# A change to a kernel

A Trainium2 kernel in Tile. Each change is traced through the code before it is run; then its result is given, and at the end why.

## The inputs

From the reference program:

~~~python
D_MODEL = 1024
BATCH = 1
SEQ = 512
DEPTH = 2
GRID_W = 64
CTX_LEN = 256
D_MIX = D_MODEL
D_RWKV = D_MIX // 4
RWKV_HEAD_DIM = 64
RWKV_HEADS = D_RWKV // RWKV_HEAD_DIM
DECAY_LORA = 64
ICL_LORA = 64
D_CONV = D_MIX // 4
CONV_WIDTH = 3
D_ATTN = D_MIX // 2
DIFF_HEAD_DIM = 64
DIFF_V_DIM = 2 * DIFF_HEAD_DIM
DIFF_HEADS = D_ATTN // DIFF_V_DIM
Q_BLOCK = 128
ROPE_THETA = 10000.0
ROPE_AXIS_DIM = DIFF_HEAD_DIM // 2
NORM_EPS = 1e-6
RWKV_GN_EPS = 64e-5
IN_SPLITS = (D_RWKV, D_RWKV, D_RWKV, DECAY_LORA, DECAY_LORA, ICL_LORA, ICL_LORA, D_RWKV,
             D_CONV, D_CONV, D_CONV, D_CONV,
             D_ATTN, D_ATTN, D_ATTN, D_ATTN)
D_IN = 4 * D_RWKV + 2 * DECAY_LORA + 2 * ICL_LORA + 4 * D_CONV + 4 * D_ATTN
CHUNK = 64
N_LEFT_CHUNKS = 8
BAND = (N_LEFT_CHUNKS + 1) * CHUNK
HEAD_DIM = 64
N_HEADS_A = 8
N_HEADS_B = 8
A_W = N_HEADS_A * HEAD_DIM
B_W = N_HEADS_B * HEAD_DIM
MIX_W = A_W + B_W
REL_CLIP = 256
LRU_WIDTH = D_MODEL
LRU_BLOCKS = 4
CONV_WIDTH_2 = 4
def setup_inputs(seed=0):
    out = dict(first_inputs(seed))
    for name, value in second_inputs(seed + 1).items():
        if name != "x":
            out[name + "_2"] = value
    return out
def setup_inputs(seed=0):
    import zlib
    import numpy as np
    out = dict(_drawn_inputs(seed))
    spreads = {}
    factors = {'rwkv_w_up': 5.761,
     'rwkv_ln_g': 3.906,
     'rwkv_ln_b': 30.235,
     'diff_subln_g': 2.734,
     'rg_b_a_2': 58.555,
     'rg_b_i_2': 27.394}
    for name, (base, spread) in spreads.items():
        noise = np.random.default_rng([zlib.crc32(name.encode()), seed]).standard_normal(out[name].shape)
        drawn = base * np.exp(spread * noise) if base else spread * noise
        out[name] = __import__('jax').numpy.asarray(drawn.astype(out[name].dtype))
    for name, factor in factors.items():
        out[name] = (out[name] * factor).astype(out[name].dtype)
    return out
~~~

## The kernel

This version passes the check below. Parts that the changes do not touch are left out, as marked.

~~~python
import math
from contextlib import ExitStack
import numpy as np
import concourse.bass as bass
import concourse.tile as tile
from concourse import mybir
F32 = mybir.dt.float32
F32R = mybir.dt.float32r
AF = mybir.ActivationFunctionType
ALU = mybir.AluOpType
AX = mybir.AxisListType
PSUM = bass.MemoryType.PSUM
DRAM = bass.MemoryType.DRAM
P = 128
D = 1024
KC = 8
TL = 512
TC = 256
T = TL + TC
DEPTH = 2
DFF = 2816
NF = DFF // P
EPS = 1e-6
GN_EPS = 64e-5
def _cols(v):
    v = np.asarray(v, np.float32)
    return v.reshape(v.shape[:-1] + (v.shape[-1] // P, P))
class Pack:
    def __init__(self):
        self.parts, self.off, self.n = [], {}, 0
    def add(self, name, arr):
        arr = np.ascontiguousarray(np.asarray(arr, np.float32))
        assert arr.shape[0] == P and arr.ndim == 2, (name, arr.shape)
        self.off[name] = (self.n, arr.shape[1])
        self.parts.append(arr)
        self.n += arr.shape[1]
    def array(self):
        return np.ascontiguousarray(np.concatenate(self.parts, axis=1))
def rope_tables():
    rows = TL // 64
    row = np.repeat(np.arange(rows, dtype=np.float32), 64)
    col = np.tile(np.arange(64, dtype=np.float32), rows)
# ... lines 43 to 53 left out
def const_pack():
# ... lines 55 to 58 left out
    same = (i[:, None] // 64) == (i[None, :] // 64)
# ... lines 60 to 74 left out
    k.add("db", ((i % 64) // 16)[:, None] == np.arange(4)[None, :])
    tt = np.arange(512)
    k.add("rs0", np.broadcast_to((tt % 64 != 0).astype(np.float32), (P, 512)))
    k.add("rs1", np.broadcast_to((tt % 64 != 63).astype(np.float32), (P, 512)))
    even = (i < 64).astype(np.float32)[:, None]
    k.add("even", even)
    k.add("odd", 1.0 - even)
    cos, sin = rope_tables()
    k.add("cos", cos)
    k.add("sin", sin)
    return k
def param_pack(a):
    k = Pack()
# ... lines 88 to 107 left out
def _wt(w, nk=8):
    K, N = w.shape
    return np.ascontiguousarray(w.reshape(K // (P * nk), nk, P, N // P, P).transpose(3, 0, 2, 1, 4))
# ... lines 111 to 125 left out
    rb = np.pad(a["attn_rel_bias_2"][0], ((0, 0), (127, 127)), mode="edge")
# ... lines 127 to 139 left out
POFF = None
def _offsets():
    z = lambda *s: np.zeros(s, np.float32)
    dummy = dict(norm_pre_g=z(2, D), norm_post_g=z(2, D), mod_b=z(2, 3 * D), rwkv_w0=z(2, 2, 256), rwkv_a0=z(2, 2, 256),
                 rwkv_k_k=z(2, 256), rwkv_k_a=z(2, 256), rwkv_ln_g=z(2, 256), rwkv_ln_b=z(2, 256), rwkv_r_k=z(2, 4, 64),
                 conv_w=z(2, 3, 256), diff_subln_g=z(2, P), diff_lambda=z(2, 4, 64), norm_mix_pre_2=z(2, D),
                 norm_mix_post_2=z(2, D), norm_ffn_pre_2=z(2, D), norm_ffn_post_2=z(2, D), rg_conv_w_2=z(1, 4, 1, D),
                 rg_conv_b_2=z(1, D), rg_lambda_2=z(1, D), rg_b_a_2=z(1, 4, 256), rg_b_i_2=z(1, 4, 256))
    return param_pack(dummy).off, const_pack().off
class Kern:
    def __init__(self, es, tc, ins, out, dbg=None, upto=99):
        self.es, self.tc, self.nc = es, tc, tc.nc
        self.i, self.out, self.dbg_aps, self.upto = ins, out, dbg or {}, upto
        self.poff, self.coff = _offsets()
        self.uid = 0
        self.rb = 1
        self.nax = 3
    def dbg(self, name, ap):
        if name in self.dbg_aps:
            self.nc.sync.dma_start(out=self.dbg_aps[name], in_=ap)
    def pool(self, name, side=None, space=None, es=None):
        self.uid += 1
        kw = dict(name=f"{name}{self.uid}", bufs=1, reuse_waits="tile")
        if side is not None:
            kw["side"] = side
        if space is not None:
            kw["space"] = space
        return (es or self.es).enter_context(self.tc.tile_pool(**kw))
    def t(self, pool, shape, tag, bufs=1, dt=F32):
        self.uid += 1
        return pool.tile(list(shape), dt, tag=tag, name=f"{tag}_{self.uid}", bufs=bufs)
    def setup(self):
        nc = self.nc
        self.cp = self.pool("const")
        self.wp = self.pool("wts")
        n = sum(w for _, w in self.poff.values())
        self.par = self.t(self.cp, [P, n], "par")
        n = sum(w for _, w in self.coff.values())
        self.con = self.t(self.cp, [P, n], "con")
        self.cct = self.t(self.cp, [P, KC, 2], "cct")
        nc.sync.dma_start(out=self.cct, in_=self.i["cc"])
        nc.sync.dma_start(out=self.par, in_=self.i["params"])
    def pc(self, name, j=0, n=1):
        o, w = self.poff[name]
        return self.par[:, o + j:o + j + n]
    def c(self, name):
        o, w = self.coff[name]
        return self.con[:, o:o + w]
    def load_w(self, src, nk=8, ncol=P, gain=None, bufs=(3, 2)):
        nc = self.nc
        raw = self.t(self.wp, [P, nk, ncol], "wraw", bufs[0])
        nc.sync.dma_start(out=raw, in_=src)
        hi = self.t(self.wp, [P, nk, ncol], "whi", bufs[1], F32R)
        lo = self.t(self.wp, [P, nk, ncol], "wlo", bufs[1], F32R)
        nc.scalar.copy(out=hi, in_=raw)
        nc.vector.tensor_tensor(out=lo, in0=raw, in1=hi.bitcast(F32), op=ALU.subtract)
        return hi, lo
    def split(self, hi, lo, src):
        self.nc.scalar.copy(out=hi, in_=src)
        self.nc.vector.tensor_tensor(out=lo, in0=src, in1=hi.bitcast(F32), op=ALU.subtract)
    def gemm(self, ps, wl, mov, total=None):
        nc = self.nc
        tot = sum(nk for _, _, nk in wl)
        kc = 0
        for hi, lo, nk in wl:
            for k in range(nk):
                for (w, sel) in ((hi, 0), (hi, 1), (lo, 0)):
                    for pp, mv in zip(ps, mov):
                        nc.tensor.matmul(pp, lhsT=w[:, k, :], rhs=mv(kc)[sel], start=(kc == 0 and w is hi and sel == 0),
                                         stop=(kc == tot - 1 and w is lo))
                kc += 1
    def rsqrt(self, pool, v, eps, n, tag="rsq", bufs=1, mk=None):
        nc = self.nc
        mk = mk or (lambda s: self.t(pool, [P, n], tag + s, bufs))
        ve, y, tm = mk("v"), mk("y"), mk("t")
        nc.vector.tensor_scalar(out=ve, in0=v, scalar1=float(eps), scalar2=None, op0=ALU.add)
        nc.scalar.activation(y, ve, AF.Ln)
        nc.scalar.activation(y, y, AF.Exp, scale=-0.5)
        nc.vector.tensor_tensor(out=tm, in0=y, in1=y, op=ALU.mult)
        nc.vector.scalar_tensor_tensor(out=tm, in0=tm, scalar=-0.5, in1=ve, op0=ALU.mult, op1=ALU.mult)
        nc.vector.scalar_tensor_tensor(out=y, in0=tm, scalar=1.5, in1=y, op0=ALU.add, op1=ALU.mult)
        return y
    def rw_alloc(self, l, es):
        nc = self.nc
        rp = self.rp = self.pool("rw", es=es)
        R = self.R = {}
        for n in ("r", "k", "v", "m0", "m1", "ks"):
            R[n] = self.t(rp, [P, 2, T], n)
        R["lw"] = self.t(rp, [P, T], "lw")
        R["la"] = self.t(rp, [P, T], "la")
        R["wup"] = self.t(rp, [P, 2, 256], "wup")
        nc.sync.dma_start(out=R["wup"], in_=self.i["wup"][l])
        ev, od = self.c("even"), self.c("odd")
        q = R["coef"] = self.t(rp, [P, 24], "coef")
        nc.vector.tensor_scalar(out=q[:, 0:4], in0=self.pc(f"rwkv_w0{l}", 0, 4), scalar1=0.5, scalar2=None, op0=ALU.mult)
        nc.vector.tensor_scalar(out=q[:, 4:8], in0=self.pc(f"rwkv_a0{l}", 0, 4), scalar1=0.5, scalar2=None, op0=ALU.mult)
        kk, ka = self.pc(f"rwkv_k_k{l}", 0, 2), self.pc(f"rwkv_k_a{l}", 0, 2)
        nc.vector.tensor_scalar(out=q[:, 8:10], in0=kk, scalar1=od, scalar2=ev, op0=ALU.mult, op1=ALU.add)
        nc.vector.tensor_scalar(out=q[:, 10:12], in0=kk, scalar1=ev, scalar2=od, op0=ALU.mult, op1=ALU.add)
        nc.vector.tensor_scalar(out=q[:, 12:14], in0=ka, scalar1=0.5, scalar2=None, op0=ALU.mult)
        nc.vector.tensor_scalar(out=q[:, 14:16], in0=ka, scalar1=-0.5, scalar2=1.0, op0=ALU.mult, op1=ALU.add)
        hf = self.t(rp, [P, 4], "hf")
        nc.vector.tensor_scalar(out=hf[:, 0:1], in0=od, scalar1=-0.5, scalar2=None, op0=ALU.mult)
        nc.vector.tensor_scalar(out=hf[:, 1:2], in0=ev, scalar1=-0.5, scalar2=None, op0=ALU.mult)
        R["hf"] = hf
        for s0, m_oth, hcol in ((16, ev, 0), (20, od, 1)):
            for dst, src in ((s0, 12), (s0 + 2, 14)):
                nc.vector.tensor_scalar(out=q[:, dst:dst + 2], in0=q[:, src:src + 2], scalar1=m_oth, scalar2=hf[:, hcol:hcol + 1],
                                        op0=ALU.mult, op1=ALU.add)
        R["D"], R["DT"], R["X"] = [], [], []
        for i in range(self.rb):
            dd = self.t(rp, [P, 8, 64], f"D{i}")
            dt = self.t(rp, [P, 8, 64], f"DT{i}")
            xx = self.t(rp, [64, 2, 16, 16], f"X{i}")
            nc.gpsimd.memset(dd, 0.0)
            nc.gpsimd.memset(dt, 0.0)
            nc.gpsimd.memset(xx, 0.0)
            for j in range(16):
                nc.gpsimd.memset(xx[:, 0, j, j:j + 1], 1.0)
            R["D"].append(dd)
            R["DT"].append(dt)
            R["X"].append(xx)
        R["state"] = [None, None]
        R["n"] = 0
        R["ys"] = None
    def rw_keys(self, l):
        nc, R, rp = self.nc, self.R, self.rp
        q = R["coef"]
        for hp in range(2):
            for a, b in ((0, 512), (512, T)):
                n = b - a
                sq = self.t(rp, [P, 512], "tmp", 4)
                nc.scalar.activation(sq[:, :n], R["k"][:, hp, a:b], AF.Square, scale=self.pc(f"rwkv_k_k{l}", hp))
                ps = self.t(self.pa, [P, 512], "ax", self.nax)
                nc.tensor.matmul(ps[:, :n], lhsT=self.c("bd"), rhs=sq[:, :n], start=True, stop=True)
                ss = self.t(rp, [P, 512], "tmp", 4)
                nc.vector.tensor_scalar(out=ss[:, :n], in0=ps[:, :n], scalar1=1e-24, scalar2=None, op0=ALU.max)
                nc.scalar.activation(ss[:, :n], ss[:, :n], AF.Ln)
                for j in (0, 1):
                    rn = self.t(rp, [P, 512], "tmp", 4)
                    nc.scalar.activation(rn[:, :n], ss[:, :n], AF.Exp, scale=R["hf"][:, j:j + 1])
                    nc.vector.scalar_tensor_tensor(out=R[f"m{j}"][:, hp, a:b], in0=R["k"][:, hp, a:b],
                                                   scalar=q[:, 8 + 2 * j + hp:9 + 2 * j + hp], in1=rn[:, :n], op0=ALU.mult, op1=ALU.mult)
    def rw_vt(self, tb):
        nc, R, rp = self.nc, self.R, self.rp
        ident = self.c("ident")
        ps = self.t(self.pa, [P, 8, 64], "ax", self.nax)
        vt = self.t(rp, [P, 8, 64], "vt", self.rb)
        for c in range(4):
            for hp in range(2):
                for e in range(2):
                    h = slice(e * 64, e * 64 + 64)
                    nc.tensor.matmul(ps[h, c * 2 + hp, :], lhsT=R["v"][h, hp, tb * 256 + c * 64:tb * 256 + c * 64 + 64], rhs=ident[h, h],
                                     start=True, stop=True)
        nc.scalar.copy(out=vt, in_=ps)
        return vt
    def rw_stage(self, l, d, st, with_y):
        nc, R, rp, pa = self.nc, self.R, self.rp, self.pa
        q = R["coef"]
        tb = st if (d == 0 or st == 0) else 3 - st
        sl = slice(tb * 256, tb * 256 + 256)
        dh = slice(d * 64, d * 64 + 64)
        par = R["n"] % self.rb
        if with_y and R["ys"] is None:
            R["ys"] = self.t(rp, [P, 2, T], "k")
        R["n"] += 1
        tmp = lambda: self.t(rp, [P, 512], "tmp", 4)
        v3 = lambda ap: ap.rearrange("p (a b) -> p a b", a=2)
        outs = []
        for j, src in ((0, "lw"), (1, "la")):
            ps = self.t(pa, [P, 512], "ax", self.nax)
            th = tmp()
            for hp in range(2):
                nc.tensor.matmul(ps[:, hp * 256:hp * 256 + 256], lhsT=R["wup"][dh, j, hp * 128:hp * 128 + 128], rhs=R[src][dh, sl],
                                 start=True, stop=True)
                nc.scalar.activation(th[:, hp * 256:hp * 256 + 256], ps[:, hp * 256:hp * 256 + 256], AF.Tanh, scale=0.5,
                                     bias=q[:, 4 * j + 2 * d + hp:4 * j + 2 * d + hp + 1])
            outs.append(th)
        th, ta = outs
        nc.vector.tensor_scalar(out=th, in0=th, scalar1=1.0, scalar2=-0.5 * math.exp(-0.5), op0=ALU.add, op1=ALU.mult)
        cum = tmp()
        rv = slice(None) if d == 0 else slice(None, None, -1)
        nc.vector.tensor_tensor_scan(out=cum[:, rv], data0=self.c(f"rs{d}")[:, rv], data1=th[:, rv], initial=0.0, op0=ALU.mult, op1=ALU.add)
        pp = self.t(rp, [P, 8, 65], "pp", self.rb)
        pi = self.t(rp, [P, 8, 64], "pi", self.rb)
        cu = cum.rearrange("p (a b) -> p a b", b=64)
        if d == 0:
            pc, pv, edge, last = pp[:, :, 1:65], pp[:, :, 0:64], pp[:, :, 0:1], pp[:, :, 64:65]
        else:
            pc, pv, edge, last = pp[:, :, 0:64], pp[:, :, 1:65], pp[:, :, 64:65], pp[:, :, 0:1]
        nc.gpsimd.memset(edge, 1.0)
        nc.scalar.activation(pc, cu, AF.Exp)
        nc.scalar.activation(pi, cu, AF.Exp, scale=-1.0)
        plast = self.t(rp, [P, 8], "plast", 2)
        nc.vector.tensor_copy(out=plast, in_=last.rearrange("p a b -> p (a b)"))
        G = self.t(rp, [P, 8, 2, 64], "G", self.rb)
        AR = self.t(rp, [P, 8, 2, 64], "AR", self.rb)
        first = (d == 0) if st == 0 else (st == 1)
        for j in range(2):
            f = tmp()
            for hp in range(2):
                nc.vector.tensor_scalar(out=f[:, hp * 256:hp * 256 + 256], in0=ta[:, hp * 256:hp * 256 + 256],
                                        scalar1=q[:, 16 + 4 * j + hp:17 + 4 * j + hp], scalar2=q[:, 18 + 4 * j + hp:19 + 4 * j + hp],
                                        op0=ALU.mult, op1=ALU.add)
            nc.vector.tensor_tensor(out=v3(f), in0=v3(f), in1=R[f"m{j}"][:, :, sl], op=ALU.mult)
            nc.vector.tensor_tensor(out=G[:, :, j, :], in0=f.rearrange("p (a b) -> p a b", b=64), in1=pi, op=ALU.mult)
            if with_y:
                h = slice(0, 64) if j == 0 else slice(64, 128)
                if first:
                    nc.scalar.copy(out=R["ks"][h, :, sl], in_=v3(f)[h])
                else:
                    nc.vector.tensor_tensor(out=R["ks"][h, :, sl], in0=R["ks"][h, :, sl], in1=v3(f)[h], op=ALU.add)
        m4 = lambda n, h: R[n][h, :, sl].rearrange("p a (c s) -> p a c s", s=64)
        p4 = lambda ap: ap.rearrange("p (a c) s -> p a c s", a=2)
        for e in range(2):
            h = slice(e * 64, e * 64 + 64)
            nc.vector.tensor_tensor(out=p4(AR[h, :, 0, :]), in0=m4(f"m{1 - e}", h), in1=p4(pv[h]), op=ALU.mult)
        if with_y:
            nc.vector.tensor_tensor(out=p4(AR[:, :, 1, :]), in0=m4("r", slice(0, P)), in1=p4(pc), op=ALU.mult)
        AS = self.t(rp, [P, 4, 2, 2, 128], "AS", self.rb)
        msk = self.con[:, self.coff[f"ms{d}"][0]:self.coff[f"ms{d}"][0] + 128]
        nn = 128 if with_y else 64
        for cc in range(2):
            for e in range(2):
                h = slice(e * 64, e * 64 + 64)
                ps = self.t(pa, [P, 2, 2, 128], "ax", self.nax)
                for c in range(2):
                    for hp in range(2):
                        u = hp * 4 + cc * 2 + c
                        nc.tensor.matmul(ps[:, c, hp, 0:nn], lhsT=G[h, u, :, :], rhs=AR[h, u, 0:nn // 64, :], start=True, stop=True)
                nc.vector.tensor_tensor(out=AS[:, cc * 2:cc * 2 + 2, :, e, 0:nn].rearrange("p a b n -> p (a b) n"),
                                        in0=ps[:, :, :, 0:nn].rearrange("p a b n -> p (a b) n"),
                                        in1=msk[:, 0:nn].unsqueeze(1).broadcast_to([P, 4, nn]), op=ALU.mult)
        GT = self.t(rp, [P, 4, 2, 128], "GT", self.rb)
        for cc in range(2):
            ps = self.t(pa, [P, 2, 2, 128], "ax", self.nax)
            for c in range(2):
                for hp in range(2):
                    nc.tensor.matmul(ps[:, c, hp, :], lhsT=G[:, hp * 4 + cc * 2 + c, :, :], rhs=self.c("ident"), start=True, stop=True)
            nc.scalar.copy(out=GT[:, cc * 2:cc * 2 + 2, :, :], in_=ps)
        self.uid += 1
        scr = self.dp.tile([64, 256], F32, tag="scr", name=f"scr{self.uid}", bufs=4)
# ... lines 382 to 386 left out
        S = self.t(rp, [64, 16, 16], "S", self.rb)
        nc.sync.dma_start(out=S, in_=scr.rearrange("u (s t) -> u s t", t=16))
        X = R["X"][par]
# ... lines 390 to 397 left out
        nc.scalar.copy(out=X[:, 1, :, :], in_=X[:, 0, :, :].rearrange("p i j -> p j i"))
        scr2 = self.dp.tile([64, 2, 256], F32, tag="scr2", name=f"scrb{self.uid}", bufs=4)
# ... lines 400 to 407 left out
        W = self.t(rp, [P, 8, 64], "W", self.rb)
        ps = self.t(pa, [P, 8, 64], "ax", self.nax)
        for c in range(4):
            for hp in range(2):
                for e in range(2):
                    h = slice(64 - e * 64, 128 - e * 64)
                    nc.tensor.matmul(ps[h, c * 2 + hp, :], lhsT=AS[h, c, hp, e, 0:64], rhs=Dm[h, c * 2 + hp, :], start=True, stop=True)
        nc.vector.tensor_tensor(out=W, in0=ps, in1=self.c(f"mo{1 - d}").unsqueeze(1).broadcast_to([P, 8, 64]), op=ALU.mult)
        cur = DT
        for it in range(3):
            ps = self.t(pa, [P, 8, 64], "ax", self.nax)
            nx = self.t(rp, [P, 8, 64], "TT" if it == 2 else "Yn", self.rb if it == 2 else 2)
            for u in range(8):
                for e in range(2):
                    h = slice(e * 64, e * 64 + 64)
                    nc.tensor.matmul(ps[h, u, :], lhsT=W[h, u, :], rhs=cur[h, u, :], start=True, stop=True)
            nc.vector.tensor_tensor(out=nx, in0=ps, in1=DT, op=ALU.add)
            cur = nx
        TT = cur
        UV = self.t(rp, [P, 4, 2, 2, 64], "UV", self.rb)
        vt = self.rw_vt(tb)
        for e in range(2):
            h = slice(e * 64, e * 64 + 64)
            nc.scalar.copy(out=UV[h, :, :, e, :].rearrange("p c a n -> p (c a) n"), in_=vt[h])
        yp = self.t(pa, [P, 2, 4, 64], "yp", 1) if with_y else None
        for c in (range(4) if d == 0 else range(3, -1, -1)):
            S0 = R["state"][d]
# ... lines 435 to 465 left out
            if with_y:
                for hp in range(2):
                    for e in range(2):
                        h = slice(e * 64, e * 64 + 64)
                        nc.tensor.matmul(yp[h, hp, c, :], lhsT=UV[:, c, hp, e, :], rhs=AS[:, c, hp, e, 64:128], start=True, stop=S0 is None)
                        if S0 is not None:
                            nc.tensor.matmul(yp[h, hp, c, :], lhsT=S0[h, hp, :], rhs=AR[h, hp * 4 + c, 1, :], start=False, stop=True)
        if with_y:
            y3 = yp.rearrange("p a c s -> p a (c s)")
            if first:
                nc.scalar.copy(out=R["ys"][:, :, sl], in_=y3)
            else:
                nc.vector.tensor_tensor(out=R["ys"][:, :, sl], in0=R["ys"][:, :, sl], in1=y3, op=ALU.add)
    def rw_readout(self, l, tb, zsrc, dst):
        nc, R, rp, pa = self.nc, self.R, self.rp, self.pa
        sl = slice(tb * 256, tb * 256 + 256)
        tmp = lambda: self.t(rp, [P, 512], "tmp", 4)
        v3 = lambda ap: ap.rearrange("p (a b) -> p a b", a=2)
        ax = lambda: self.t(pa, [P, 512], "ax", self.nax)
        ps = ax()
        yc = tmp()
        for hp in range(2):
            nc.tensor.matmul(ps[:, hp * 256:hp * 256 + 256], lhsT=self.c("cen"), rhs=R["ys"][:, hp, sl], start=True, stop=True)
        nc.scalar.copy(out=yc, in_=ps)
        sq = tmp()
        nc.scalar.activation(sq, ps, AF.Square, scale=0.125)
        ps = ax()
        nc.tensor.matmul(ps, lhsT=self.c("bd"), rhs=sq, start=True, stop=True)
        rs = self.rsqrt(rp, ps, GN_EPS, 512, mk=lambda s: tmp())
        nc.vector.tensor_tensor(out=yc, in0=yc, in1=rs, op=ALU.mult)
        bp = tmp()
        for hp in range(2):
            s = slice(hp * 256, hp * 256 + 256)
            nc.vector.tensor_scalar(out=yc[:, s], in0=yc[:, s], scalar1=self.pc(f"rwkv_ln_g{l}", hp), scalar2=self.pc(f"rwkv_ln_b{l}", hp),
                                    op0=ALU.mult, op1=ALU.add)
            nc.vector.scalar_tensor_tensor(out=bp[:, s], in0=R["ks"][:, hp, sl], scalar=self.pc(f"rwkv_r_k{l}", hp), in1=R["r"][:, hp, sl],
                                           op0=ALU.mult, op1=ALU.mult)
        ps = ax()
        nc.tensor.matmul(ps, lhsT=self.c("bd"), rhs=bp, start=True, stop=True)
        bo = tmp()
        nc.vector.tensor_tensor(out=v3(bo), in0=v3(ps), in1=R["v"][:, :, sl], op=ALU.mult)
        nc.vector.tensor_tensor(out=yc, in0=yc, in1=bo, op=ALU.add)
        z = tmp()
        col = slice(512, 768) if tb == 0 else slice(tb * 256 - 256, tb * 256)
        for hp in range(2):
            nc.sync.dma_start(out=z[:, hp * 256:hp * 256 + 256], in_=zsrc[hp][:, col])
        nc.vector.tensor_tensor(out=yc, in0=yc, in1=z, op=ALU.mult)
        for hp in range(2):
            nc.sync.dma_start(out=dst[hp][:, col], in_=yc[:, hp * 256:hp * 256 + 256])
    def mod_setup(self):
        nc = self.nc
        sc = self.t(self.cp, [P, KC, 2], "silc")
        nc.scalar.activation(sc, self.cct, AF.Tanh, scale=0.5)
        nc.vector.scalar_tensor_tensor(out=sc.rearrange("p a b -> p (a b)"), in0=sc.rearrange("p a b -> p (a b)"), scalar=1.0,
                                       in1=self.cct.rearrange("p a b -> p (a b)"), op0=ALU.add, op1=ALU.mult)
        nc.vector.tensor_scalar(out=sc, in0=sc, scalar1=0.5, scalar2=None, op0=ALU.mult)
        self.c4 = self.t(self.cp, [P, KC, 4], "c4", 1, F32R)
        nc.scalar.copy(out=self.c4[:, :, 0:2], in_=sc)
        nc.vector.tensor_tensor(out=self.c4[:, :, 2:4], in0=sc, in1=self.c4[:, :, 0:2].bitcast(F32), op=ALU.subtract)
        self.mod = [self.t(self.cp, [P, 24, 2], f"mod{l}") for l in range(2)]
    def mod_block(self, l, nb):
        nc = self.nc
        ps = self.t(self.pm, [P, 512], "mm", self.nmm)
# ... lines 529 to 531 left out
                kc = pcx * 2 + k
                nc.tensor.matmul(ps[0:4, :], lhsT=self.c4[:, kc, :], rhs=hi[:, k, :], start=kc == 0, stop=False)
                nc.tensor.matmul(ps[0:4, :], lhsT=self.c4[:, kc, :], rhs=lo[:, k, :], start=False, stop=kc == 7)
        row = self.t(self.cp, [4, 512], "modrow", 1)
        nc.scalar.copy(out=row, in_=ps[0:4, :])
        pt = self.t(self.pm, [P, 4, 2], "mm", self.nmm)
        for c in range(4):
            nc.tensor.matmul(pt[:, c, :], lhsT=row[:, c * 128:c * 128 + 128], rhs=self.c("sel4")[0:4, :], start=True, stop=True)
        nc.vector.tensor_tensor(out=self.mod[l][:, nb * 4:nb * 4 + 4, :], in0=pt,
                                in1=self.pc(f"mod_b{l}", nb * 4, 4).unsqueeze(2).broadcast_to([P, 4, 2]), op=ALU.add)
    def prenorm_mod(self, l, x, hp_):
        nc = self.nc
# ... lines 544 to 553 left out
        rs = [self.rsqrt(tp, v[g][:, 0:s.stop - s.start], EPS, s.stop - s.start, tag=f"pn{g}") for s, g in grp]
        G = self.t(tp, [P, KC, 2], "G1")
# ... lines 556 to 564 left out
        return hi, lo
    def proj(self, w, lat=True, ctx=True):
        hi, lo = self.h
        wh, wl = self.load_w(w)
        ps, mv = [], []
        out = [None, None]
        for g, (on, s) in enumerate(((lat, slice(0, 512)), (ctx, slice(512, 768)))):
            if on:
                t = self.t(self.pm, [P, 512], "mm", self.nmm)[:, 0:s.stop - s.start]
                out[g] = t
                ps.append(t)
                mv.append(lambda kc, s=s: (hi[:, kc, s], lo[:, kc, s]))
        self.gemm(ps, [(wh, wl, 8)], mv)
        return out
    def silu2(self, dst, ps, pool):
        nc = self.nc
        n = ps.shape[-1]
        th = self.t(pool, [P, 512], "sth", 1)[:, 0:n]
        nc.scalar.activation(th, ps, AF.Tanh, scale=0.5)
        nc.vector.scalar_tensor_tensor(out=dst, in0=th, scalar=1.0, in1=ps, op0=ALU.add, op1=ALU.mult)
    def layer(self, l):
        nc, tc = self.nc, self.tc
        last = l == DEPTH - 1
        W = self.i["win"][l]
        dt = lambda nm, n=T: self.dp.tile([P, n], F32, tag=f"{nm}_{l}", name=f"{nm}_{l}", bufs=1)
        D_ = dict()
        for n in ("zr0", "zr1", "yr0", "yr1", "yc0", "yc1"):
            D_[n] = dt(n)
        for h in range(4):
            for n in ("q", "k", "z"):
                D_[f"{n}{h}"] = dt(f"{n}{h}")
        for b in range(6):
            D_[f"v{b}"] = dt(f"v{b}", 512)
        self.D_ = D_
        ctxo = not last
        with ExitStack() as es:
# ... lines 601 to 621 left out
            else:
                self.xs = self.dp.tile([P, KC, TL], F32, tag="xs", name="xs", bufs=1)
                nc.sync.dma_start(out=self.xs, in_=self.x[:, :, 0:512])
                self.xes.close()
            st = self.pool("st", es=es)
            ST = lambda: self.t(st, [P, T], "st", 3)
            self.rw_alloc(l, es)
            R = self.R
            def rput(dst, ps):
                nc.scalar.copy(out=dst[:, 256:768], in_=ps[0]) if ps[0] is not None else None
                if ps[1] is not None:
                    nc.vector.tensor_copy(out=dst[:, 0:256], in_=ps[1])
            for hp in range(2):
                rput(R["k"][:, hp, :], self.proj(W[2 + hp]))
            self.rw_keys(l)
            for hp in range(2):
                rput(R["v"][:, hp, :], self.proj(W[4 + hp]))
            ps = self.proj(W[6])
            nc.scalar.activation(R["lw"][:, 256:768], ps[0], AF.Tanh)
            nc.scalar.activation(R["lw"][:, 0:256], ps[1], AF.Tanh)
            rput(R["la"], self.proj(W[7]))
            for hp in range(2):
                rput(R["r"][:, hp, :], self.proj(W[hp], ctx=ctxo))
            for hp in range(2):
                ps = self.proj(W[8 + hp], ctx=ctxo)
                s = ST()
                self.silu2(s[:, 0:512], ps[0], st)
                n = 512
                if ctxo:
                    self.silu2(s[:, 512:768], ps[1], st)
                    n = T
                nc.gpsimd.tensor_scalar(out=s[:, 0:n], in0=s[:, 0:n], scalar1=0.5, scalar2=None, op0=ALU.mult)
                nc.sync.dma_start(out=D_[f"zr{hp}"][:, 0:n], in_=s[:, 0:n])
            for stg in range(3):
                for d in range(2):
                    self.rw_stage(l, d, stg, with_y=ctxo or stg > 0)
            for tb in range(0 if ctxo else 1, 3):
                self.rw_readout(l, tb, (D_["zr0"], D_["zr1"]), (D_["yr0"], D_["yr1"]))
            seqs = ((0, 512, 0), (512, 768, 1)) if ctxo else ((0, 512, 0),)
            for j in range(2):
                pc_ = self.proj(W[12 + j], ctx=ctxo)
                u = ST()
                for a, b, g in seqs:
                    nc.scalar.copy(out=u[:, a:b], in_=pc_[g])
                ph = self.proj(W[14 + j], ctx=ctxo)
                for a, b, g in seqs:
                    nc.vector.tensor_tensor(out=u[:, a:b], in0=ph[g], in1=u[:, a:b], op=ALU.mult)
# ... lines 669 to 735 left out
    def attn_phase(self, l, es):
        nc = self.nc
        last = l == DEPTH - 1
        D_ = self.D_
        lam0 = 0.8 - 0.6 * math.exp(-0.3 * l)
        yp = self.pool("yhl", es=es)
        self.yh = [(self.t(yp, [P, T], f"yhi{c}", 1, F32R), self.t(yp, [P, T], f"ylo{c}", 1, F32R)) for c in range(8)]
        n = TL if last else T
        with ExitStack() as e2:
# ... lines 745 to 747 left out
            AXT = lambda: self.t(pa, [P, 512], "ax", 4)
# ... lines 749 to 753 left out
            ex = self.t(ap, [P, 2], "ex")
            nc.scalar.activation(ex, pl[:, 0:2], AF.Exp)
            nlam = self.t(ap, [P, 1], "nlam")
            nc.vector.tensor_tensor(out=nlam, in0=ex[:, 1:2], in1=ex[:, 0:1], op=ALU.subtract)
            nc.vector.tensor_scalar(out=nlam, in0=nlam, scalar1=-lam0, scalar2=None, op0=ALU.add)
            sg = self.t(ap, [P, 1], "sg")
            nc.vector.tensor_scalar(out=sg, in0=self.pc(f"subln{l}"), scalar1=0.5 * (1.0 - lam0), scalar2=None, op0=ALU.mult)
            for c, nm in enumerate(("yr0", "yr1", "yc0", "yc1")):
                y = self.t(ap, [P, T], "yl", 2)
                nc.sync.dma_start(out=y[:, 0:n], in_=D_[nm][:, 0:n])
                self.split(self.yh[c][0][:, 0:n], self.yh[c][1][:, 0:n], y[:, 0:n])
            for h in range(4):
                qk = {}
                for nm in ("q", "k"):
                    m = T if nm == "k" else n
                    raw = self.t(ap, [P, T], "qkr", 2)
                    nc.sync.dma_start(out=raw[:, 0:m], in_=D_[f"{nm}{h}"][:, 0:m])
                    a, b = self.t(ap, [P, T], nm + "hi", 2, F32R), self.t(ap, [P, T], nm + "lo", 2, F32R)
# ... lines 772 to 780 left out
                for qp in range(2 if last else 3):
# ... lines 782 to 786 left out
                    for qi in range(2):
# ... lines 788 to 808 left out
                        A = self.t(ap, [P, T], "A", 2)
# ... lines 810 to 815 left out
                                nc.tensor.transpose(pt[:, (b - b0) * 128:(b - b0) * 128 + 128], A[:, b * 128:b * 128 + 128], self.c("ident"))
# ... lines 817 to 837 left out
        last = l == DEPTH - 1
# ... lines 839 to 871 left out
    def stats(self, x, n=KC):
        nc = self.nc
        v = self.t(self.pm, [P, 512], "mm", self.nmm)
        for kc in range(n):
            sq = self.t(self.np_, [P, 512], "sq", 2)
            nc.scalar.activation(sq, x[:, kc, :], AF.Square, scale=1.0 / 32)
            nc.tensor.matmul(v, lhsT=self.c("ones"), rhs=sq, start=kc == 0, stop=kc == n - 1)
        return v
# ... lines 880 to 882 left out
        rs = self.rsqrt(self.np_, v, EPS, 512, tag="rsq")
# ... lines 884 to 890 left out
    def proj2(self, w):
        hi, lo = self.h
        wh, wl = self.load_w(w)
        ps = self.t(self.pm, [P, 512], "mm", self.nmm)
        self.gemm([ps], [(wh, wl, 8)], [lambda kc: (hi[:, kc, :], lo[:, kc, :])])
        return ps
# ... lines 897 to 908 left out
        rs = self.rsqrt(self.np_, acc, EPS, 512, tag="rsq")
# ... lines 910 to 912 left out
    def second_setup(self, es):
        nc = self.nc
        self.pm = self.pool("pm2", space=PSUM, es=es)
        self.nmm = 3
        self.np_ = self.pool("nrm", es=es)
        self.hp_ = self.pool("h2", es=es)
    def attn2(self):
        nc = self.nc
        with ExitStack() as es:
            pa = self.pool("pa2", space=PSUM, es=es)
            AXT = lambda: self.t(pa, [P, 512], "ax", 4)
# ... lines 924 to 970 left out
            self.gemm_out(lambda m: [(self.i["wout2"][m], 8)], lambda kc: yh[kc], "norm_mix_post_2", 0, es)
    def chunk_attn(self, ap, AXT, qk, h, hd, vhi, vlo, c64):
        nc = self.nc
        (qh, ql), (kh, kl) = qk
# ... lines 975 to 997 left out
                nc.tensor.transpose(pt[:, b * 128:b * 128 + 128], s[:, b * 128:b * 128 + 128], self.c("ident"))
# ... lines 999 to 1006 left out
        return po
    def stick_attn(self, ap, AXT, qk, h, vhi, vlo, c64, tri, m8):
        nc = self.nc
        (qh, ql), (kh, kl) = qk
# ... lines 1011 to 1062 left out
    def rglru(self):
        nc = self.nc
        with ExitStack() as es:
# ... lines 1066 to 1068 left out
            with ExitStack() as e2:
                rp = self.pool("rg", es=e2)
                self.prenorm("norm_mix_pre_2", 1)
                W = lambda tag, b=2: self.t(rp, [P, 512], tag, b)
# ... lines 1073 to 1145 left out
def build(tc, aps, out, dbg=None, upto=99):
    with ExitStack() as es:
        K = Kern(es, tc, aps, out, dbg, upto)
        K.setup()
        K.dp = K.pool("dram", space=DRAM)
# ... lines 1151 to 1169 left out
def kernel(**inputs):
# ... lines 1171 to 1174 left out
    aps = {k[3:-5]: nc.dram_tensor(k, v.shape, mybir.dt.from_np(v.dtype), kind="ExternalInput").ap() for k, v in arrays.items()}
    out = nc.dram_tensor("out_0_dram", (P, KC, TL), F32, kind="ExternalOutput").ap()
# ... lines 1177 to 1182 left out
~~~

## The check

Each version is built for the chip and then run in the instruction-level simulator with its race detector on. The run must end, and the outputs must be finite and agree with the reference within bounds. A version can fail by a data race, a semaphore race, a deadlock, NaN or inf, wrong values, a read of memory that it has not written, or a refusal by the build. The simulator fills memory that was never written with NaN and refuses most reads of bytes that still belong to an earlier tile. Tile gives a tile its slot at its first write; tiles of one tag take their slots in the order in which the code first writes them, while other ready work may be reordered; a deadlock over slots is found when the kernel is built.

## Change 1, to the kernel above

~~~diff
--- before.py
+++ after.py
@@ -75,7 +75,6 @@
     k.add("db", ((i % 64) // 16)[:, None] == np.arange(4)[None, :])
     tt = np.arange(512)
     k.add("rs0", np.broadcast_to((tt % 64 != 0).astype(np.float32), (P, 512)))
-    k.add("rs1", np.broadcast_to((tt % 64 != 63).astype(np.float32), (P, 512)))
     even = (i < 64).astype(np.float32)[:, None]
     k.add("even", even)
     k.add("odd", 1.0 - even)
@@ -153,6 +152,8 @@
         self.poff, self.coff = _offsets()
         self.uid = 0
         self.rb = 1
+        self.cb = 2
+        self.nst = 4
         self.nax = 3
     def dbg(self, name, ap):
         if name in self.dbg_aps:
@@ -223,8 +224,8 @@
         nc = self.nc
         rp = self.rp = self.pool("rw", es=es)
         R = self.R = {}
-        for n in ("r", "k", "v", "m0", "m1", "ks"):
-            R[n] = self.t(rp, [P, 2, T], n)
+        for n in ("r", "v", "m0", "m1", "ks0", "ks1", "ys0", "ys1"):
+            R[n] = self.dp.tile([P, 2, T], F32, tag=f"rw{n}_{l}", name=f"rw{n}_{l}", bufs=1)
         R["lw"] = self.t(rp, [P, T], "lw")
         R["la"] = self.t(rp, [P, T], "la")
         R["wup"] = self.t(rp, [P, 2, 256], "wup")
@@ -261,35 +262,41 @@
             R["X"].append(xx)
         R["state"] = [None, None]
         R["n"] = 0
-        R["ys"] = None
-    def rw_keys(self, l):
+    def rw_keys(self, l, ks, st):
         nc, R, rp = self.nc, self.R, self.rp
         q = R["coef"]
+        lns = []
         for hp in range(2):
+            sq = self.t(st, [P, T], "st", self.nst)
+            nc.scalar.activation(sq, ks[hp], AF.Square, scale=self.pc(f"rwkv_k_k{l}", hp))
             for a, b in ((0, 512), (512, T)):
-                n = b - a
-                sq = self.t(rp, [P, 512], "tmp", 4)
-                nc.scalar.activation(sq[:, :n], R["k"][:, hp, a:b], AF.Square, scale=self.pc(f"rwkv_k_k{l}", hp))
                 ps = self.t(self.pa, [P, 512], "ax", self.nax)
-                nc.tensor.matmul(ps[:, :n], lhsT=self.c("bd"), rhs=sq[:, :n], start=True, stop=True)
-                ss = self.t(rp, [P, 512], "tmp", 4)
-                nc.vector.tensor_scalar(out=ss[:, :n], in0=ps[:, :n], scalar1=1e-24, scalar2=None, op0=ALU.max)
-                nc.scalar.activation(ss[:, :n], ss[:, :n], AF.Ln)
-                for j in (0, 1):
-                    rn = self.t(rp, [P, 512], "tmp", 4)
-                    nc.scalar.activation(rn[:, :n], ss[:, :n], AF.Exp, scale=R["hf"][:, j:j + 1])
-                    nc.vector.scalar_tensor_tensor(out=R[f"m{j}"][:, hp, a:b], in0=R["k"][:, hp, a:b],
-                                                   scalar=q[:, 8 + 2 * j + hp:9 + 2 * j + hp], in1=rn[:, :n], op0=ALU.mult, op1=ALU.mult)
+                nc.tensor.matmul(ps[:, :b - a], lhsT=self.c("bd"), rhs=sq[:, a:b], start=True, stop=True)
+                nc.vector.tensor_scalar(out=sq[:, a:b], in0=ps[:, :b - a], scalar1=1e-24, scalar2=None, op0=ALU.max)
+            lns.append(sq)
+        for hp in range(2):
+            nc.scalar.activation(lns[hp], lns[hp], AF.Ln)
+        for hp in range(2):
+            for j in (0, 1):
+                rn = self.t(st, [P, T], "st", self.nst)
+                nc.scalar.activation(rn, lns[hp], AF.Exp, scale=R["hf"][:, j:j + 1])
+                nc.vector.scalar_tensor_tensor(out=rn, in0=ks[hp], scalar=q[:, 8 + 2 * j + hp:9 + 2 * j + hp], in1=rn, op0=ALU.mult, op1=ALU.mult)
+                nc.sync.dma_start(out=R[f"m{j}"][:, hp, :], in_=rn)
+    def rw_load(self, n, tb, bufs):
+        t = self.t(self.rp, [P, 2, 256], "l" + n, bufs)
+        self.nc.sync.dma_start(out=t, in_=self.R[n][:, :, tb * 256:tb * 256 + 256])
+        return t
     def rw_vt(self, tb):
         nc, R, rp = self.nc, self.R, self.rp
         ident = self.c("ident")
         ps = self.t(self.pa, [P, 8, 64], "ax", self.nax)
         vt = self.t(rp, [P, 8, 64], "vt", self.rb)
+        vl = self.rw_load("v", tb, 1)
         for c in range(4):
             for hp in range(2):
                 for e in range(2):
                     h = slice(e * 64, e * 64 + 64)
-                    nc.tensor.matmul(ps[h, c * 2 + hp, :], lhsT=R["v"][h, hp, tb * 256 + c * 64:tb * 256 + c * 64 + 64], rhs=ident[h, h],
+                    nc.tensor.matmul(ps[h, c * 2 + hp, :], lhsT=vl[h, hp, c * 64:c * 64 + 64], rhs=ident[h, h],
                                      start=True, stop=True)
         nc.scalar.copy(out=vt, in_=ps)
         return vt
@@ -300,11 +307,10 @@
         sl = slice(tb * 256, tb * 256 + 256)
         dh = slice(d * 64, d * 64 + 64)
         par = R["n"] % self.rb
-        if with_y and R["ys"] is None:
-            R["ys"] = self.t(rp, [P, 2, T], "k")
-        R["n"] += 1
         tmp = lambda: self.t(rp, [P, 512], "tmp", 4)
         v3 = lambda ap: ap.rearrange("p (a b) -> p a b", a=2)
+        ml = [self.rw_load(f"m{j}", tb, 2) for j in range(2)]
+        rl = self.rw_load("r", tb, 2) if with_y else None
         outs = []
         for j, src in ((0, "lw"), (1, "la")):
             ps = self.t(pa, [P, 512], "ax", self.nax)
@@ -319,7 +325,7 @@
         nc.vector.tensor_scalar(out=th, in0=th, scalar1=1.0, scalar2=-0.5 * math.exp(-0.5), op0=ALU.add, op1=ALU.mult)
         cum = tmp()
         rv = slice(None) if d == 0 else slice(None, None, -1)
-        nc.vector.tensor_tensor_scan(out=cum[:, rv], data0=self.c(f"rs{d}")[:, rv], data1=th[:, rv], initial=0.0, op0=ALU.mult, op1=ALU.add)
+        nc.vector.tensor_tensor_scan(out=cum[:, rv], data0=self.c("rs0"), data1=th[:, rv], initial=0.0, op0=ALU.mult, op1=ALU.add)
         pp = self.t(rp, [P, 8, 65], "pp", self.rb)
         pi = self.t(rp, [P, 8, 64], "pi", self.rb)
         cu = cum.rearrange("p (a b) -> p a b", b=64)
@@ -330,33 +336,29 @@
         nc.gpsimd.memset(edge, 1.0)
         nc.scalar.activation(pc, cu, AF.Exp)
         nc.scalar.activation(pi, cu, AF.Exp, scale=-1.0)
-        plast = self.t(rp, [P, 8], "plast", 2)
+        plast = self.t(rp, [P, 8], "plast", 3)
         nc.vector.tensor_copy(out=plast, in_=last.rearrange("p a b -> p (a b)"))
         G = self.t(rp, [P, 8, 2, 64], "G", self.rb)
-        AR = self.t(rp, [P, 8, 2, 64], "AR", self.rb)
-        first = (d == 0) if st == 0 else (st == 1)
+        AR = self.t(rp, [P, 8, 2, 64], "AR", self.cb)
         for j in range(2):
             f = tmp()
             for hp in range(2):
                 nc.vector.tensor_scalar(out=f[:, hp * 256:hp * 256 + 256], in0=ta[:, hp * 256:hp * 256 + 256],
                                         scalar1=q[:, 16 + 4 * j + hp:17 + 4 * j + hp], scalar2=q[:, 18 + 4 * j + hp:19 + 4 * j + hp],
                                         op0=ALU.mult, op1=ALU.add)
-            nc.vector.tensor_tensor(out=v3(f), in0=v3(f), in1=R[f"m{j}"][:, :, sl], op=ALU.mult)
+            nc.vector.tensor_tensor(out=v3(f), in0=v3(f), in1=ml[j], op=ALU.mult)
             nc.vector.tensor_tensor(out=G[:, :, j, :], in0=f.rearrange("p (a b) -> p a b", b=64), in1=pi, op=ALU.mult)
             if with_y:
                 h = slice(0, 64) if j == 0 else slice(64, 128)
-                if first:
-                    nc.scalar.copy(out=R["ks"][h, :, sl], in_=v3(f)[h])
-                else:
-                    nc.vector.tensor_tensor(out=R["ks"][h, :, sl], in0=R["ks"][h, :, sl], in1=v3(f)[h], op=ALU.add)
-        m4 = lambda n, h: R[n][h, :, sl].rearrange("p a (c s) -> p a c s", s=64)
+                nc.sync.dma_start(out=R[f"ks{d}"][h, :, sl], in_=v3(f)[h])
+        m4 = lambda t, h: t[h].rearrange("p a (c s) -> p a c s", s=64)
         p4 = lambda ap: ap.rearrange("p (a c) s -> p a c s", a=2)
         for e in range(2):
             h = slice(e * 64, e * 64 + 64)
-            nc.vector.tensor_tensor(out=p4(AR[h, :, 0, :]), in0=m4(f"m{1 - e}", h), in1=p4(pv[h]), op=ALU.mult)
+            nc.vector.tensor_tensor(out=p4(AR[h, :, 0, :]), in0=m4(ml[1 - e], h), in1=p4(pv[h]), op=ALU.mult)
         if with_y:
-            nc.vector.tensor_tensor(out=p4(AR[:, :, 1, :]), in0=m4("r", slice(0, P)), in1=p4(pc), op=ALU.mult)
-        AS = self.t(rp, [P, 4, 2, 2, 128], "AS", self.rb)
+            nc.vector.tensor_tensor(out=p4(AR[:, :, 1, :]), in0=m4(rl, slice(0, P)), in1=p4(pc), op=ALU.mult)
+        AS = self.t(rp, [P, 4, 2, 2, 128], "AS", self.cb)
         msk = self.con[:, self.coff[f"ms{d}"][0]:self.coff[f"ms{d}"][0] + 128]
         nn = 128 if with_y else 64
         for cc in range(2):
@@ -370,7 +372,7 @@
                 nc.vector.tensor_tensor(out=AS[:, cc * 2:cc * 2 + 2, :, e, 0:nn].rearrange("p a b n -> p (a b) n"),
                                         in0=ps[:, :, :, 0:nn].rearrange("p a b n -> p (a b) n"),
                                         in1=msk[:, 0:nn].unsqueeze(1).broadcast_to([P, 4, nn]), op=ALU.mult)
-        GT = self.t(rp, [P, 4, 2, 128], "GT", self.rb)
+        GT = self.t(rp, [P, 4, 2, 128], "GT", self.cb)
         for cc in range(2):
             ps = self.t(pa, [P, 2, 2, 128], "ax", self.nax)
             for c in range(2):
@@ -416,7 +418,7 @@
         cur = DT
         for it in range(3):
             ps = self.t(pa, [P, 8, 64], "ax", self.nax)
-            nx = self.t(rp, [P, 8, 64], "TT" if it == 2 else "Yn", self.rb if it == 2 else 2)
+            nx = self.t(rp, [P, 8, 64], "TT" if it == 2 else "Yn", self.cb if it == 2 else 2)
             for u in range(8):
                 for e in range(2):
                     h = slice(e * 64, e * 64 + 64)
@@ -424,7 +426,7 @@
             nc.vector.tensor_tensor(out=nx, in0=ps, in1=DT, op=ALU.add)
             cur = nx
         TT = cur
-        UV = self.t(rp, [P, 4, 2, 2, 64], "UV", self.rb)
+        UV = self.t(rp, [P, 4, 2, 2, 64], "UV", self.cb)
         vt = self.rw_vt(tb)
         for e in range(2):
             h = slice(e * 64, e * 64 + 64)
@@ -471,47 +473,47 @@
                         if S0 is not None:
                             nc.tensor.matmul(yp[h, hp, c, :], lhsT=S0[h, hp, :], rhs=AR[h, hp * 4 + c, 1, :], start=False, stop=True)
         if with_y:
-            y3 = yp.rearrange("p a c s -> p a (c s)")
-            if first:
-                nc.scalar.copy(out=R["ys"][:, :, sl], in_=y3)
-            else:
-                nc.vector.tensor_tensor(out=R["ys"][:, :, sl], in0=R["ys"][:, :, sl], in1=y3, op=ALU.add)
-    def rw_readout(self, l, tb, zsrc, dst):
-        nc, R, rp, pa = self.nc, self.R, self.rp, self.pa
+            y3 = tmp()
+            nc.scalar.copy(out=y3, in_=yp.rearrange("p a c s -> p (a c s)"))
+            nc.sync.dma_start(out=R[f"ys{d}"][:, :, sl], in_=v3(y3))
+    def rw_readout(self, l, tb, zsrc, pool, ax, put):
+        nc, R = self.nc, self.R
         sl = slice(tb * 256, tb * 256 + 256)
-        tmp = lambda: self.t(rp, [P, 512], "tmp", 4)
         v3 = lambda ap: ap.rearrange("p (a b) -> p a b", a=2)
-        ax = lambda: self.t(pa, [P, 512], "ax", self.nax)
+        T_ = lambda n: self.t(pool, [P, 512], "ro" + n, 1)
+        def load(n, src):
+            t = T_(n)
+            nc.sync.dma_start(out=v3(t), in_=src[:, :, sl])
+            return t
+        yc, y1 = load("y0", R["ys0"]), load("y1", R["ys1"])
+        nc.vector.tensor_tensor(out=yc, in0=yc, in1=y1, op=ALU.add)
         ps = ax()
-        yc = tmp()
-        for hp in range(2):
-            nc.tensor.matmul(ps[:, hp * 256:hp * 256 + 256], lhsT=self.c("cen"), rhs=R["ys"][:, hp, sl], start=True, stop=True)
+        nc.tensor.matmul(ps, lhsT=self.c("cen"), rhs=yc, start=True, stop=True)
         nc.scalar.copy(out=yc, in_=ps)
-        sq = tmp()
-        nc.scalar.activation(sq, ps, AF.Square, scale=0.125)
+        nc.scalar.activation(y1, ps, AF.Square, scale=0.125)
         ps = ax()
-        nc.tensor.matmul(ps, lhsT=self.c("bd"), rhs=sq, start=True, stop=True)
-        rs = self.rsqrt(rp, ps, GN_EPS, 512, mk=lambda s: tmp())
+        nc.tensor.matmul(ps, lhsT=self.c("bd"), rhs=y1, start=True, stop=True)
+        rs = self.rsqrt(pool, ps, GN_EPS, 512, mk=lambda s: T_("g" + s))
         nc.vector.tensor_tensor(out=yc, in0=yc, in1=rs, op=ALU.mult)
-        bp = tmp()
+        bp, k1 = load("k0", R["ks0"]), load("k1", R["ks1"])
+        rl, vl = load("r", R["r"]), load("v", R["v"])
+        nc.vector.tensor_tensor(out=bp, in0=bp, in1=k1, op=ALU.add)
         for hp in range(2):
             s = slice(hp * 256, hp * 256 + 256)
             nc.vector.tensor_scalar(out=yc[:, s], in0=yc[:, s], scalar1=self.pc(f"rwkv_ln_g{l}", hp), scalar2=self.pc(f"rwkv_ln_b{l}", hp),
                                     op0=ALU.mult, op1=ALU.add)
-            nc.vector.scalar_tensor_tensor(out=bp[:, s], in0=R["ks"][:, hp, sl], scalar=self.pc(f"rwkv_r_k{l}", hp), in1=R["r"][:, hp, sl],
+            nc.vector.scalar_tensor_tensor(out=bp[:, s], in0=bp[:, s], scalar=self.pc(f"rwkv_r_k{l}", hp), in1=rl[:, s],
                                            op0=ALU.mult, op1=ALU.mult)
         ps = ax()
         nc.tensor.matmul(ps, lhsT=self.c("bd"), rhs=bp, start=True, stop=True)
-        bo = tmp()
-        nc.vector.tensor_tensor(out=v3(bo), in0=v3(ps), in1=R["v"][:, :, sl], op=ALU.mult)
-        nc.vector.tensor_tensor(out=yc, in0=yc, in1=bo, op=ALU.add)
-        z = tmp()
+        nc.vector.tensor_tensor(out=vl, in0=ps, in1=vl, op=ALU.mult)
+        nc.vector.tensor_tensor(out=yc, in0=yc, in1=vl, op=ALU.add)
         col = slice(512, 768) if tb == 0 else slice(tb * 256 - 256, tb * 256)
         for hp in range(2):
-            nc.sync.dma_start(out=z[:, hp * 256:hp * 256 + 256], in_=zsrc[hp][:, col])
-        nc.vector.tensor_tensor(out=yc, in0=yc, in1=z, op=ALU.mult)
+            nc.sync.dma_start(out=k1[:, hp * 256:hp * 256 + 256], in_=zsrc[hp][:, col])
+        nc.vector.scalar_tensor_tensor(out=yc, in0=yc, scalar=0.5, in1=k1, op0=ALU.mult, op1=ALU.mult)
         for hp in range(2):
-            nc.sync.dma_start(out=dst[hp][:, col], in_=yc[:, hp * 256:hp * 256 + 256])
+            put(hp, col, yc[:, hp * 256:hp * 256 + 256])
     def mod_setup(self):
         nc = self.nc
         sc = self.t(self.cp, [P, KC, 2], "silc")
@@ -588,7 +590,7 @@
         W = self.i["win"][l]
         dt = lambda nm, n=T: self.dp.tile([P, n], F32, tag=f"{nm}_{l}", name=f"{nm}_{l}", bufs=1)
         D_ = dict()
-        for n in ("zr0", "zr1", "yr0", "yr1", "yc0", "yc1"):
+        for n in ("zr0", "zr1", "yc0", "yc1"):
             D_[n] = dt(n)
         for h in range(4):
             for n in ("q", "k", "z"):
@@ -624,24 +626,32 @@
                 nc.sync.dma_start(out=self.xs, in_=self.x[:, :, 0:512])
                 self.xes.close()
             st = self.pool("st", es=es)
-            ST = lambda: self.t(st, [P, T], "st", 3)
+            ST = lambda: self.t(st, [P, T], "st", self.nst)
             self.rw_alloc(l, es)
             R = self.R
             def rput(dst, ps):
-                nc.scalar.copy(out=dst[:, 256:768], in_=ps[0]) if ps[0] is not None else None
+                if ps[0] is not None:
+                    nc.scalar.copy(out=dst[:, 256:768], in_=ps[0])
                 if ps[1] is not None:
                     nc.vector.tensor_copy(out=dst[:, 0:256], in_=ps[1])
+            ks = []
             for hp in range(2):
-                rput(R["k"][:, hp, :], self.proj(W[2 + hp]))
-            self.rw_keys(l)
-            for hp in range(2):
-                rput(R["v"][:, hp, :], self.proj(W[4 + hp]))
+                ks.append(ST())
+                rput(ks[hp], self.proj(W[2 + hp]))
+            self.rw_keys(l, ks, st)
             ps = self.proj(W[6])
             nc.scalar.activation(R["lw"][:, 256:768], ps[0], AF.Tanh)
             nc.scalar.activation(R["lw"][:, 0:256], ps[1], AF.Tanh)
             rput(R["la"], self.proj(W[7]))
-            for hp in range(2):
-                rput(R["r"][:, hp, :], self.proj(W[hp], ctx=ctxo))
+            for n, base, cx in (("r", 0, ctxo), ("v", 4, True)):
+                for hp in range(2):
+                    s = ST()
+                    rput(s, self.proj(W[base + hp], ctx=cx))
+                    o = 0 if cx else 256
+                    nc.sync.dma_start(out=R[n][:, hp, o:T], in_=s[:, o:T])
+            for stg in range(3):
+                for d in range(2):
+                    self.rw_stage(l, d, stg, with_y=ctxo or stg > 0)
             for hp in range(2):
                 ps = self.proj(W[8 + hp], ctx=ctxo)
                 s = ST()
@@ -650,13 +660,7 @@
                 if ctxo:
                     self.silu2(s[:, 512:768], ps[1], st)
                     n = T
-                nc.gpsimd.tensor_scalar(out=s[:, 0:n], in0=s[:, 0:n], scalar1=0.5, scalar2=None, op0=ALU.mult)
                 nc.sync.dma_start(out=D_[f"zr{hp}"][:, 0:n], in_=s[:, 0:n])
-            for stg in range(3):
-                for d in range(2):
-                    self.rw_stage(l, d, stg, with_y=ctxo or stg > 0)
-            for tb in range(0 if ctxo else 1, 3):
-                self.rw_readout(l, tb, (D_["zr0"], D_["zr1"]), (D_["yr0"], D_["yr1"]))
             seqs = ((0, 512, 0), (512, 768, 1)) if ctxo else ((0, 512, 0),)
             for j in range(2):
                 pc_ = self.proj(W[12 + j], ctx=ctxo)
@@ -758,8 +762,11 @@
             nc.vector.tensor_scalar(out=nlam, in0=nlam, scalar1=-lam0, scalar2=None, op0=ALU.add)
             sg = self.t(ap, [P, 1], "sg")
             nc.vector.tensor_scalar(out=sg, in0=self.pc(f"subln{l}"), scalar1=0.5 * (1.0 - lam0), scalar2=None, op0=ALU.mult)
-            for c, nm in enumerate(("yr0", "yr1", "yc0", "yc1")):
-                y = self.t(ap, [P, T], "yl", 2)
+            for tb in range(1 if last else 0, 3):
+                self.rw_readout(l, tb, (D_["zr0"], D_["zr1"]), ap, AXT,
+                                lambda hp, col, y: self.split(self.yh[hp][0][:, col], self.yh[hp][1][:, col], y))
+            for c, nm in ((2, "yc0"), (3, "yc1")):
+                y = self.t(ap, [P, T], "qkr", 2)
                 nc.sync.dma_start(out=y[:, 0:n], in_=D_[nm][:, 0:n])
                 self.split(self.yh[c][0][:, 0:n], self.yh[c][1][:, 0:n], y[:, 0:n])
             for h in range(4):
~~~

### Trace

1. The diff in order.
- `const_pack`: `rs1` is dropped, 512 fp32 columns of `con`.
- `__init__`: `self.cb = 2` and `self.nst = 4` are new names.
- `rw_alloc`: six SBUF tiles `[P, 2, T]` go. `r, v, m0, m1, ks0, ks1, ys0, ys1` become DRAM tiles.
- `rw_keys`: takes `ks, st`; `sq` and `rn` now use tag `st` of pool `st`, and the results go to DRAM.
- `rw_load`, `rw_vt`: new tags `lm0, lm1, lr, lv`, reloaded from DRAM.
- `rw_stage`: tags `AR, AS, GT, TT, UV` get 2 slots, `plast` 3. The scan mask becomes `rs0`. `ks{d}` and `ys{d}` are stored by DMA.
- `rw_readout`: moves to `attn_phase`, with tags `roy0` to `rov` in `ap`, and ends in `split`.
- `layer`: the k halves are `ST()` tiles. r and v go through `ST()` to DRAM. The stages run before the z projections. The 0.5 on z moves into the readout.
- `attn_phase`: tag `yl` goes, and `yc0/yc1` use `qkr`.

2. Scan mask. The old d=1 mask read at column 511-t is zero where (511-t) % 64 = 63, which is t % 64 = 0. At t=0 column 511 is read and 511 % 64 = 63, so zero. At t=64 column 447 is read and 447 % 64 = 63, so zero. At t=511 column 0 gives one. This equals `rs0` read forward, while `data1` and `out` stay reversed. The values match.

3. `st` slots in `layer` before `rw_keys`. The pool is `st = self.pool("st", es=es)` and `ST = lambda: self.t(st, [P, T], "st", self.nst)`, with nst = 4. The name `nst` is created by this diff, whose only assignment to it is 4, so unprinted lines that the diff does not alter do not redefine it through this change. Tiles in order of first write:
- `ks.append(ST())`, hp=0: ks0, first written by `nc.scalar.copy(out=dst[:, 256:768], in_=ps[0])`. Slot A.
- hp=1: ks1. Slot B.
Neither has had its last reader.

4. `rw_keys`, first loop.
- hp=0: `sq = self.t(st, [P, T], "st", self.nst)`, first written by `nc.scalar.activation(sq, ks[hp], AF.Square, ...)`. Slot C.
- Its two column ranges, 0:512 and 512:768, go through an `ax` PSUM tile and come back by `nc.vector.tensor_scalar(out=sq[:, a:b], ...)`. `lns.append(sq)` keeps it.
- hp=1: second sq. Slot D.
Four tiles of tag `st` now exist, and all 4 slots are taken. The `AF.Ln` loop works in place on `lns[0]` and `lns[1]` and takes no slot.

5. Can one of the four be released before the fifth is written? The fifth is `rn` for hp=0, j=0, first written by `nc.scalar.activation(rn, lns[hp], AF.Exp, scale=R["hf"][:, j:j + 1])`. The remaining readers of each holder are:
- ks0: `nc.vector.scalar_tensor_tensor(out=rn, in0=ks[hp], ...)` at (0,0) and (0,1). The first takes `in1=rn`, so it needs the fifth tile written.
- ks1: the same instruction at (1,0) and (1,1), which read the seventh and eighth tiles.
- lns0: the Exp at (0,0), which is the waiting instruction itself, and the Exp at (0,1), which writes the sixth tile.
- lns1: the Exps at (1,0) and (1,1), which write the seventh and eighth tiles.
Tiles of one tag are first written in code order, so tiles six to eight cannot be first written ahead of tile five. Every holder's release therefore lies behind the fifth tile's first write, and that write needs a released slot.

6. Might reordering or another shape of release break the cycle? The Squares' reads of ks0 and ks1 are earlier but are not the last reads. `reuse_waits="tile"` in `pool` does not create a fifth slot. `sth` in the same pool is another tag with its own slot and is not used yet. The first multiplication cannot run early, because its `in1` is `rn`. No ordering of the ready work gives up a slot. At least one more slot would be needed by these lines. The cycle appears in layer 0 and does not depend on timing.

7. Does the old form show the same count? There, `R["k"]` had its own tag outside the rotation, and `tmp` with 4 slots held `ss` and two `rn` in one trip. Those released trip by trip. The new form lifts the Ln over both halves and also holds both k halves in the same tag, giving 2 + 2 held and 0 free.

8. Remaining places: DRAM halves. In the last layer r is written only for `o:T` with o = 256. `rl` is loaded only if `with_y`, which means st > 0 and tb 1 or 2, so columns 256:768. The readout starts at tb=1 there as well. m0, m1 and v are written over 0:768. `ks{d}` is written in two partition halves, j=0 rows 0:64 and j=1 rows 64:128; `ys{d}` is written whole per tb for both d. Every read has a writer of that name.

9. Factor on z. `silu2` gives twice silu, the GpSimd multiplication is removed, and `scalar=0.5` in the readout restores it. For tb=0 the column slice is 512:768, and for tb=1 and 2 it is 0:256 and 256:512, matching the layout of `zr`. `split` into `yh` covers 0:512 in the last layer, equal to n.

10. `k1` reuse in the readout. k1 is read by the add into `bp`, then overwritten by the z DMA. It is the same tile, so Tile's tracked write-after-read orders it. The overview page of the Trainium skill says engines synchronise only through semaphores; here Tile emits those from the accesses.

11. Operand legality. `nc.vector.tensor_tensor(out=vl, in0=ps, in1=vl, ...)` has one PSUM input, and the Trainium skill's PSUM page allows a VectorE instruction at most one. The `cen` product is 512 fp32 columns, one bank. The PSUM result `yp` is copied by ScalarE into `tmp` before its DMA, as the same page's rule that DMA cannot reach PSUM requires.

12. Space in the rw phase, per partition. Removed: 6 × 6144 + 2048 = 38912. Added: st 3072; AR 4096, AS 8192, GT 4096, TT 2048, UV 4096; lm0 4096, lm1 4096, lr 4096, lv 2048; plast 32. That is 39968, a net growth of 1056 bytes. In `ap` nine `ro` tiles add 18432 and `yl` removes 6144. The totals cannot be formed because other tiles are unprinted, so a space refusal stays open but unsupported.

13. Weighing. The data paths of steps 2 and 8 to 11 hold. The slot cycle of steps 4 to 6 is certain on every schedule and is met in the first layer: four `st` slots are held by ks0, ks1 and the two logarithm tiles, and the first `rn` waits for one of them for ever. The forecast is a deadlock over slots, reported when the kernel is built, before any value is computed. The only rival is a refusal for space, which the printed lines do not establish.

Verdict before the run: it deadlocks (chance of passing: 3 in 100).

### Result

The version deadlocked.

~~~text
DeadlockException: Deadlock detected!
Tile pp_254_1416 (needed by I-1418, InstMemset from kernel.py::336) is waiting for a slot of tag 'pp' of pool 'rw105' (bufs=1); all of that tag's slots are held by pp_178_1026.
Tile st_132_633 (needed by I-634, InstActivation from kernel.py::282) is waiting for a slot of tag 'st' of pool 'st104' (bufs=4); all of that tag's slots are held by st_114_497, st_120_556, st_126_615, st_129_623.
Tile mm_162_892 (needed by I-894, InstMatmult from kernel.py::209) is waiting for a slot of tag 'mm' of pool 'pm7' (bufs=4); all of that tag's slots are held by mm_150_772, mm_151_773, mm_156_832, mm_157_833.
Tile whi_625_3369 (needed by I-3371, InstTensorCopy from kernel.py::195) is waiting for a slot of tag 'whi' of pool 'wts2' (bufs=2); all of that tag's slots are held by whi_160_888, whi_166_948.
Tile wraw_646_3554 (needed by I-3555, InstDMACopy from kernel.py::192) is waiting for a slot of tag 'wraw' of pool 'wts2' (bufs=3); all of that tag's slots are held by wraw_624_3367, wraw_632_3431, wraw_640_3495.
If the tiles on a line above must be live at the same time, raise bufs= for their tag or give some of them another tag.
  line 1184, in kernel: with tile.TileContext(nc) as tc:
~~~

## Trying a fix

Step 5 of the trace found this fault. `st_132_633`, first written at kernel.py::282, is the first `rn`; its holders `st_114_497`, `st_120_556`, `st_126_615` and `st_129_623` are the two k tiles and the two logarithm tiles, which fill bufs=4. The repair gives `rn` slots outside that tag: the idle `tmp` slots add no bytes.

~~~diff
--- before.py
+++ after.py
@@ -279,8 +279,10 @@
         for hp in range(2):
             for j in (0, 1):
-                rn = self.t(st, [P, T], "st", self.nst)
-                nc.scalar.activation(rn, lns[hp], AF.Exp, scale=R["hf"][:, j:j + 1])
-                nc.vector.scalar_tensor_tensor(out=rn, in0=ks[hp], scalar=q[:, 8 + 2 * j + hp:9 + 2 * j + hp], in1=rn, op0=ALU.mult, op1=ALU.mult)
-                nc.sync.dma_start(out=R[f"m{j}"][:, hp, :], in_=rn)
+                for a, b in ((0, 512), (512, T)):
+                    rn = self.t(rp, [P, 512], "tmp", 4)
+                    nc.scalar.activation(rn[:, :b - a], lns[hp][:, a:b], AF.Exp, scale=R["hf"][:, j:j + 1])
+                    nc.vector.scalar_tensor_tensor(out=rn[:, :b - a], in0=ks[hp][:, a:b], scalar=q[:, 8 + 2 * j + hp:9 + 2 * j + hp],
+                                                   in1=rn[:, :b - a], op0=ALU.mult, op1=ALU.mult)
+                    nc.sync.dma_start(out=R[f"m{j}"][:, hp, a:b], in_=rn[:, :b - a])
     def rw_load(self, n, tb, bufs):
         t = self.t(self.rp, [P, 2, 256], "l" + n, bufs)
~~~

Each `rn` piece now needs one `tmp` slot and gives it back after its own DMA, so the four `st` holders reach their last readers. The waits on `pp`, `mm`, `whi` and `wraw` lie downstream and should go with it. The two ranges write all 768 columns. The patch adds no space, but growth of 12288 bytes in `ap` and 1056 in the rw phase could still be refused, and unprinted lines may hide another fault. A pass is the likelier end. Chance of passing: 84 in 100.

The patched version passed the check.

The run confirms the cause: with `rn` on `tmp` the build orders everything, the four downstream waits are gone and the values agree, though the patched version was not run on a chip. It cures the fault. The stages' own `tmp` tiles now take their slots after the eight `rn` pieces, an order that the failing version did not have. It gives up the full-width `rn`: four Exps, multiplications and stores become eight of each. The space growth that the forecast feared was not refused.

## Why change 1 failed

The rule that decides the case is Tile's: tiles of one tag are first written in code order, so when the last reader of each holder needs a later tile of that tag, no schedule frees a slot. It comes from the stated behaviour of Tile. Before the change, k stood in `R["k"]` under its own tag, and each trip of the old loop finished with its `tmp` tiles.

On a chip. The build stops while the instructions are being ordered, so no program exists and nothing reaches a chip.

The trace in hindsight. The forecast was right, by the right cause. Steps 4 to 6 decided it, and they hold. Step 12 left the space question open, since unprinted tiles keep the total from being formed; the patched version takes the same tags and sizes as the failing one and was not refused, so the growth fits. Its pass also shows that the data paths of steps 2 and 8 to 11 give right values in the simulator. No second fault showed.

To carry over. When a change makes more tiles of a rotating tag live at once, count at each allocation the earlier tiles whose last use cannot come before the new tile's first write, and require at least one slot beyond them.
